# A change to a kernel

A Trainium2 kernel in Tile. Each change is traced through the code before it is run; then its result is given, and at the end why.

## The inputs

From the reference program:

~~~python
D_MODEL = 1024
BATCH = 1
SEQ = 1024
DEPTH = 2
CHUNK = 64
Q_BLOCK = 128
N_MIXERS = 2
N_A = (DEPTH + 1) // 2
N_B = DEPTH // 2
MLA_HEADS = 8
MLA_NOPE = 128
MLA_ROPE = 64
MLA_V = 128
MLA_Q_RANK = 384
MLA_KV_RANK = 256
MLA_IN = MLA_Q_RANK + MLA_KV_RANK + MLA_ROPE
ROPE_THETA = 10000.0
DIFF_HEADS = 8
DIFF_HEAD_DIM = 64
DIFF_V = 2 * DIFF_HEAD_DIM
DIFF_IN = 3 * DIFF_HEADS * 2 * DIFF_HEAD_DIM
D_FF = -(-8 * D_MODEL // (3 * 256)) * 256
ALPHA = (2 * DEPTH) ** 0.25
BETA = (8 * DEPTH) ** -0.25
LN_EPS = 1e-5
RMS_EPS = 1e-6
NEG_BIG = -1e30
kernel_name = "hybrid_mla_diffattn_deepnorm_encoder"
_drawn_inputs = setup_inputs
def setup_inputs(seed: int = 0) -> dict:
    key = jax.random.key(seed)
    ks = jax.random.split(key, 24)
    n = jax.random.normal
    f = jnp.float32
    d = D_MODEL
    return {
        "x": n(ks[0], (BATCH, SEQ, d), f),
        "mla_w_in": n(ks[1], (N_A, d, MLA_IN), f) * d ** -0.5,
        "mla_g_q": 1.0 + 0.02 * n(ks[2], (N_A, MLA_Q_RANK), f),
        "mla_g_kv": 1.0 + 0.02 * n(ks[3], (N_A, MLA_KV_RANK), f),
        "mla_w_uq": n(ks[4], (N_A, MLA_Q_RANK, MLA_HEADS * (MLA_NOPE + MLA_ROPE)), f) * MLA_Q_RANK ** -0.5,
        "mla_w_ukv": n(ks[5], (N_A, MLA_KV_RANK, MLA_HEADS * (MLA_NOPE + MLA_V)), f) * MLA_KV_RANK ** -0.5,
        "mla_w_o": n(ks[6], (N_A, MLA_HEADS * MLA_V, d), f) * (MLA_HEADS * MLA_V) ** -0.5 * BETA,
        "diff_w_in": n(ks[7], (N_B, d, DIFF_IN), f) * d ** -0.5,
        "diff_lam_q1": 0.1 * n(ks[8], (N_B, DIFF_HEAD_DIM), f),
        "diff_lam_k1": 0.1 * n(ks[9], (N_B, DIFF_HEAD_DIM), f),
        "diff_lam_q2": 0.1 * n(ks[10], (N_B, DIFF_HEAD_DIM), f),
        "diff_lam_k2": 0.1 * n(ks[11], (N_B, DIFF_HEAD_DIM), f),
        "diff_g_sub": 1.0 + 0.02 * n(ks[12], (N_B, DIFF_V), f),
        "diff_w_o": n(ks[13], (N_B, DIFF_HEADS * DIFF_V, d), f) * (DIFF_HEADS * DIFF_V) ** -0.5 * BETA,
        "ln_mix_g": 1.0 + 0.02 * n(ks[14], (DEPTH, d), f),
        "ln_mix_b": 0.02 * n(ks[15], (DEPTH, d), f),
        "ffn_w_gu": n(ks[16], (DEPTH, d, 2 * D_FF), f) * d ** -0.5,
        "ffn_w_down": n(ks[17], (DEPTH, D_FF, d), f) * D_FF ** -0.5 * BETA,
        "ln_ffn_g": 1.0 + 0.02 * n(ks[18], (DEPTH, d), f),
        "ln_ffn_b": 0.02 * n(ks[19], (DEPTH, d), f),
    }
def setup_inputs(seed=0):
    import zlib
    import numpy as np
    out = dict(_drawn_inputs(seed))
    spreads = {}
    factors = {'mla_g_q': 8.0, 'mla_g_kv': 8.0, 'diff_lam_k1': 8.0, 'diff_lam_q2': 8.0, 'diff_g_sub': 8.0}
    for name, (base, spread) in spreads.items():
        noise = np.random.default_rng([zlib.crc32(name.encode()), seed]).standard_normal(out[name].shape)
        drawn = base * np.exp(spread * noise) if base else spread * noise
        out[name] = __import__('jax').numpy.asarray(drawn.astype(out[name].dtype))
    for name, factor in factors.items():
        out[name] = (out[name] * factor).astype(out[name].dtype)
    return out
~~~

## The kernel

This version passes the check below. Parts that the changes do not touch are left out, as marked.

~~~python
import itertools
import math
from contextlib import ExitStack
import concourse.bass as bass
import concourse.tile as tile
from concourse import mybir
from concourse._compat import with_exitstack
F32 = mybir.dt.float32
F32R = mybir.dt.float32r
AF = mybir.ActivationFunctionType
ALU = mybir.AluOpType
PSUM = bass.MemoryType.PSUM
DRAM = bass.MemoryType.DRAM
P = 128
S = 1024
D = 1024
NTB = S // P
KD = D // P
H = 8
RQ = 384
RKV = 256
NQ = RQ // P
NKV = RKV // P
ROPE = 64
DFF = 2816
NFF = DFF // P
ALPHA = 4.0 ** 0.25
LN_EPS = 1e-5
RMS_EPS = 1e-6
MLA_SCALE = float(192.0 ** -0.5)
LAMBDA_INIT = 0.8 - 0.6 * math.exp(-0.3)
BIGF = 3.0e38
PS_BUFS = (4, 2, 2)
PS_BUFS_A = (2, 3, 3)
PS_BUFS_B = (3, 2, 2, 1)
LAST_ORDER = (6, 7, 4, 5, 2, 3, 0, 1)
@with_exitstack
def trunk(
    ctx: ExitStack,
    tc: tile.TileContext,
    x,
    xt_in,
    w_in_a,
    w_a1,
    w_a2,
    g_q,
    g_kv,
    w_o_a,
    w_b_qk,
    w_b_v,
    lam_q1,
    lam_k1,
    lam_q2,
    lam_k2,
    g_sub,
    w_o_b,
    ln_mix_g,
    ln_mix_b,
    w_gu,
    w_dn,
    ln_ffn_g,
    ln_ffn_b,
    c_ident,
    c_cos,
    c_sin,
    c_krope,
    c_bias_a,
    c_bias_b,
    out,
):
    nc = tc.nc
    V, A, G, T = nc.vector, nc.scalar, nc.gpsimd, nc.tensor
    cp = ctx.enter_context(tc.tile_pool(name="cp", bufs=1))
    sp = ctx.enter_context(tc.tile_pool(name="sp", bufs=8))
    ident = cp.tile([P, P], F32, tag="ident", name="ident")
    ones = cp.tile([P, P], F32, tag="ones", name="ones")
    cst = cp.tile([P, 48], F32, tag="cst", name="cst")
    edge = ctx.enter_context(tc.tile_pool(name="edge", bufs=1, side="right"))
    late = edge.tile([P, 504], F32, tag="edge", name="edge")
    wp = ctx.enter_context(tc.tile_pool(name="wp", bufs=3))
    big = ctx.enter_context(tc.tile_pool(name="big", bufs=5))
    ps, ps_bufs, ps_stack = None, None, None
    def banks(name, bufs):
        nonlocal ps, ps_bufs, ps_stack
        if ps_stack is not None:
            ps_stack.close()
        ps_stack, ps_bufs = ExitStack(), bufs
        ps = ps_stack.enter_context(tc.tile_pool(name=name, bufs=1, space=PSUM, reuse_waits="tile"))
    banks("ps0", PS_BUFS_A)
    dr = ctx.enter_context(tc.tile_pool(name="dr", bufs=1, space=DRAM))
    V.memset(ones, 1.0 / P)
    mhalf = cst[:, 0:2]
    V.memset(mhalf, -0.5)
    eps_rms = cst[:, 8:9]
    V.memset(eps_rms, RMS_EPS)
    def f32(t):
        return t.bitcast(F32)
    def big_tile(name, dt=F32R):
        return big.tile([P, 2, 1024], dt, tag="big", name=name)
    def ps_s(name):
        return ps.tile([P, 512], F32, tag="s", bufs=ps_bufs[0], name=name)
    def ps_m(name):
        return ps.tile([P, 512], F32, tag="m", bufs=ps_bufs[1], name=name)
    def ps_t(name):
        return ps.tile([P, 512], F32, tag="t", bufs=ps_bufs[2], name=name)
    def ps_o(name):
        return ps.tile([P, 512], F32, tag="o", bufs=ps_bufs[3], name=name) if len(ps_bufs) > 3 else ps_m(name)
    def spin(n, name):
        t = ps_s(name)
        for i in range(n):
            T.matmul(t[:, :P], ones, ones, start=True, stop=True)
    def small(name, n=1):
        return sp.tile([P, 2], F32, tag="small", name=name, bufs=22)[:, :n]
    newest = {}
    def load_w(src, cols, name, hi=None, lo=None, eng=None, raw=None, after=()):
        if raw is None:
            raw = wp.tile([P, 1024], F32, tag="wr", bufs=2, name=f"r_{name}")
        nc.sync.dma_start(raw[:, :cols], src)
        if hi is None:
            hi = wp.tile([P, 1024], F32R, tag="wh", name=f"h_{name}")
            lo = wp.tile([P, 1024], F32R, tag="wl", name=f"l_{name}")
        i = A.copy(hi[:, :cols], raw[:, :cols])
        j = (eng or G).tensor_tensor(lo[:, :cols], raw[:, :cols], f32(hi[:, :cols]), ALU.subtract)
        for k, key in zip((i, j), after):
            behind(k.ins, newest[key])
        return hi, lo
    def mm3(ps_out, pairs):
        n = len(pairs)
        for i, (lh, ll, rh, rl) in enumerate(pairs):
            T.matmul(ps_out, lh, rh, start=(i == 0), stop=False)
            T.matmul(ps_out, lh, rl, start=False, stop=False)
            T.matmul(ps_out, ll, rh, start=False, stop=(i == n - 1))
    def tr(ps_out, in_):
        T.transpose(ps_out, in_, ident)
    def bcast_row(pool, src, n, name, tag, eng=None):
        t = pool.tile([P, n], F32, tag=tag, name=name, bufs=1)
        (eng or nc.gpsimd).dma_start(t, src.partition_broadcast(P))
        return t
    def behind(i, j):
        tc.add_manual_dep(
            i, j.name,
            mybir.DependencyInfo(mybir.DependencyClass.NoSync, mybir.DependencyReason.DATA),
            reason="kept in program order",
        )
    def layer_norm(z, sums, junk, y, g, b, name, dst, n=1):
        nmu = small(f"nmu_{name}", 2)
        V.tensor_scalar(nmu[:, 0:1], sums[:, 0:1], sums[:, 1:2], -1.0 / (32 * D), ALU.add, ALU.mult)
# ... lines 148 to 166 left out
    def to_xT(y, xT, tb, name, where):
        hf, c = tb // 4, (tb % 4) * P
        for kq in range(0, KD, 4):
            pt = where[kq // 4](f"xTp_{name}_{kq}")
            for k in range(4):
                tr(pt[:, k * P:(k + 1) * P], y[:, (kq + k) * P:(kq + k + 1) * P])
            pv = pt.rearrange("p (k t) -> p k t", k=4)
            hi = xT[0][hf][:, kq:kq + 4, c:c + P]
            lo = xT[1][hf][:, kq:kq + 4, c:c + P]
            A.copy(hi, pv)
            V.tensor_tensor(lo, pv, f32(hi), ALU.subtract)
    def new_xT(pool, name):
        t = {
            (p, hf): pool.tile([P, KD, 512], F32R, tag=f"xT{p}{hf}", name=f"xT{p}{hf}_{name}")
            for hf in range(2) for p in range(2)
        }
        return [[t[p, hf] for hf in range(2)] for p in range(2)]
    def softmax_block(lp, q_pass, s_bias, i, scale, name):
# ... lines 185 to 187 left out
        l = lp.tile([P, 1024], F32, tag="l", name=f"l_{name}")
        mx = BIGF
        for b in range(nb):
            s = ps_s(f"s_{name}_{b}")
            ks = slice(b * w, (b + 1) * w)
            for j, (lh, rh) in enumerate(q_pass):
                T.matmul(s[:, :w], lh, rh[:, ks], start=(j == 0), stop=(j == len(q_pass) - 1))
            bv = s_bias[:, 896 - P * i + b * w:896 - P * i + (b + 1) * w]
# ... lines 196 to 203 left out
    def transpose_block(ptp, pts, l, i, name):
        qc = (i % 2) * P
        for jq in range(i // 4 + 1):
# ... lines 207 to 211 left out
            for jp in range(2 * jq, 2 * jq + (nj + 1) // 2):
                n = min(2, i + 1 - 2 * jp)
                if i % 2 == 0:
                    pts[jp] = tuple(
                        ptp.tile([P, 2, 256], F32R, tag=f"pt{c}", name=f"pt{c}_{name}_{jp}") for c in "hl"
                    )
                src = pt[:, (jp % 2) * 256:(jp % 2) * 256 + n * P].rearrange("p (j q) -> p j q", j=n)
                hv, lv = (t[:, :n, qc:qc + P] for t in pts[jp])
                newest["hi"] = A.copy(hv, src).ins
                newest["lo"] = V.tensor_tensor(lv, src, f32(hv), ALU.subtract).ins
    def pv_group(pts, g, v_of, name):
        po = ps_o(f"o_{name}")
        nj = 2 * g + 2
        for j in range(nj):
            hi, lo = pts[j // 2]
            vh, vl = v_of(j)
            c = slice(P, 256) if j == nj - 1 else slice(0, 256)
            first, last = j == 0, j == nj - 1
            for a, b, st, sp_ in ((vh, hi, first, False), (vh, lo, False, False), (vl, hi, False, last)):
                T.matmul(po[:, c], a, b[:, j % 2, c], start=st, stop=sp_, skip_group_check=True)
        return po
    def attention(score, turn, mix, fill, la, hp):
# ... lines 234 to 236 left out
        for b in range(la):
            score(*blocks[b])
        for b, (h, i) in enumerate(blocks):
            if b and i % 2 == 0:
                mix(blocks[b - 1][0], blocks[b - 1][1] // 2)
# ... lines 242 to 249 left out
    def out_proj(side, w_o, o_dram, x_src, x_dst, lng, lnb, xo):
        with tc.tile_pool(name="op0", bufs=2, side=side, reuse_waits="tile") as pool:
# ... lines 252 to 254 left out
            for h in range(H):
# ... lines 256 to 259 left out
                elif h == 6:
                    t = pool.tile([P, 2, D], F32R, tag=f"wo{h}", name=f"wo0_{h}", bufs=1)
# ... lines 262 to 264 left out
            for tb in LAST_ORDER:
                nm = f"a0_{tb}"
                of = pool.tile([P, H, P], F32, tag="of", name=f"of_{nm}", bufs=2)
                src = o_dram[tb // 2][:, :, (tb % 2) * P:(tb % 2) * P + P]
                nc.sync.dma_start(of, src.rearrange("h p q -> p h q"))
                ot = pool.tile([P, 2, D], F32R, tag="oh", name=f"oh_{nm}").rearrange("p a (h q) -> p a h q", h=H)
                oh, ol = ot[:, 0], ot[:, 1]
                for hs in (slice(0, 4), slice(4, 8)):
                    i = A.copy(oh[:, hs], of[:, hs])
                    j = V.tensor_tensor(ol[:, hs], of[:, hs], f32(oh[:, hs]), ALU.subtract)
                    if prev is None:
                        behind(i.ins, newest["hi"])
                        behind(j.ins, newest["lo"])
                zy = pool.tile([P, 2, D], F32, tag="zy", name=f"zy_{nm}")
                z, y = zy[:, 0], zy[:, 1]
                nc.sync.dma_start(z, x_src[tb * P:(tb + 1) * P, :])
                sums = small(f"sum_{nm}", 2)
                junk = []
                for nh in range(2):
                    c = slice(nh * 512, nh * 512 + 512)
                    m = (ps_m if nh == 0 else ps_t)(f"zp_{nm}_{nh}")
                    junk.append(m)
                    mm3(m, [(oh[:, h, :], ol[:, h, :], wo[h][0][:, c], wo[h][1][:, c]) for h in range(H)])
# ... lines 288 to 290 left out
                if tb == LAST_ORDER[-1]:
                    y = big_tile(f"y_{nm}", F32)[:, 0]
                layer_norm(z, sums, junk, y, g, b, nm, x_dst[tb * P:(tb + 1) * P, :])
                if prev is not None:
                    raw_x(prev[1], xo, prev[0], f"a0_{prev[0]}")
                prev = (tb, y)
        return lambda: raw_x(prev[1], xo, prev[0], f"a0_{prev[0]}")
    class OutProj:
        HEADS = H - 2
        def __init__(self, side, w_dr, o_dram, o_here, x_src, x_dst, scale):
            self.st = ExitStack()
            self.pool = self.st.enter_context(tc.tile_pool(name="op1", bufs=2, side=side, reuse_waits="tile"))
# ... lines 303 to 307 left out
            for h in range(H):
                if h < self.HEADS:
                    t = self.pool.tile([P, 2, D], F32R, tag=f"wo{h}", name=f"wo1_{h}", bufs=1)
                    nc.sync.dma_start(f32(t), w_dr[h])
                    self.wo.append((t[:, 0], t[:, 1]))
                else:
                    t = [wp.tile([P, D], F32R, tag=f"w{p}", name=f"w{p}o1_{h}") for p in "hl"]
# ... lines 315 to 317 left out
        def of(self, tb):
            nm, n = f"a1_{tb}", self.HEADS
            of = self.pool.tile([P, n, P], F32, tag="of", name=f"of_{nm}")
            src = self.o_dram[tb // 2][:n, :, (tb % 2) * P:(tb % 2) * P + P]
            nc.sync.dma_start(of, src.rearrange("h p q -> p h q"))
            first = tb in LAST_ORDER[:2]
            if tb == LAST_ORDER[0]:
                hl = [wp.tile([P, D], F32R, tag=f"w{p}", name=f"o{p}_{nm}") for p in "hl"]
            elif first:
                t = self.pool.tile([P, 2, D], F32R, tag="oh", name=f"oh_{nm}", bufs=1)
                hl = [t[:, p] for p in range(2)]
            else:
                t = big_tile(f"oh_{nm}")
                hl = [t[:, p] for p in range(2)]
            self.oh[tb] = [t.rearrange("p (h q) -> p h q", h=H) for t in hl]
            self.split(tb, slice(0, n), of)
            if first:
                z = wp.tile([P, D], F32, tag="wr", name=f"z_{nm}", bufs=2)
                self.z[tb] = (z, z)
            else:
                zy = big_tile(f"zy_{nm}", F32)
                self.z[tb] = (zy[:, 0], zy[:, 1])
            nc.sync.dma_start(self.z[tb][0], self.x_src[tb * P:(tb + 1) * P, :])
            self.sums[tb] = small(f"sum_{nm}", 2)
        def split(self, tb, hs, o):
            oh, ol = (t[:, hs] for t in self.oh[tb])
            A.activation(oh, o, AF.Copy, scale=self.scale)
            V.scalar_tensor_tensor(ol, o, self.scale, f32(oh), ALU.mult, ALU.subtract)
        def product(self, tb, nh, heads, stop):
# ... lines 347 to 352 left out
            for h in heads:
                for a, w in ((oh, 0), (oh, 1), (ol, 0)):
                    T.matmul(
                        m, a[:, h, :], self.wo[h][w][:, c], start=(start and h == heads[0] and a is oh and w == 0),
                        stop=(stop and h == heads[-1] and a is ol), skip_group_check=True,
                    )
        def added(self, tb, nh, scale, last):
            z, c = self.z[tb][0], slice(nh * 512, nh * 512 + 512)
            kw = {"accum_out": self.sums[tb][:, nh:nh + 1]} if last else {}
            V.scalar_tensor_tensor(z[:, c], z[:, c], scale, self.m[tb, nh], ALU.mult, ALU.add, **kw)
        def early(self, tb, heads):
            for nh in range(2):
                self.product(tb, nh, heads, heads[-1] == self.HEADS - 1)
            if heads[-1] == self.HEADS - 1:
                for nh in range(2):
                    self.added(tb, nh, ALPHA, False)
                    del self.m[tb, nh]
        def late(self, tb):
            self.split(tb, slice(self.HEADS, H), self.o_here(tb))
            first = tb in LAST_ORDER[:2]
            for nh in range(2):
                self.product(tb, nh, range(self.HEADS if first else 0, H), True)
                self.added(tb, nh, 1.0 if first else ALPHA, True)
        def rest(self, lng, lnb, xo):
            gb = big_tile("gb1", F32)
            for i, src in enumerate((lng, lnb)):
                nc.gpsimd.dma_start(gb[:, i], src.partition_broadcast(P))
            prev = None
            for tb in LAST_ORDER:
                if tb not in LAST_ORDER[:2]:
                    self.of(tb)
                if tb != LAST_ORDER[0]:
                    self.late(tb)
                z, y = self.z[tb]
                layer_norm(z, self.sums[tb], [self.m[tb, nh] for nh in range(2)], y, gb[:, 0], gb[:, 1],
# ... lines 388 to 393 left out
    def raw_x(y, xo, tb, name):
        c = slice((tb % 4) * P, (tb % 4) * P + P)
        for kh in range(2):
# ... lines 397 to 400 left out
            if tb >= 4:
                hi, lo = (t[:, :, c] for t in xo[kh, 0])
                A.copy(hi, pv)
                V.tensor_tensor(lo, pv, f32(hi), ALU.subtract)
                A.copy(xo["r", kh, 0][:, :, c], pv)
            elif kh == 0:
                V.tensor_tensor(xo["r", 0, 1][:, :, c], pv, xo["r", 0, 0][:, :, c], ALU.subtract)
            else:
                A.copy(xo["r", 1, 1][:, :, c], pv)
    def new_x(pools, name):
        xo = {}
        for kh in range(2):
            xo[kh, 0] = [
                pools[0].tile([P, 4, 512], F32R, tag=f"x{p}{kh}", name=f"x{p}{kh}_{name}", bufs=1) for p in "hl"
            ]
        for tag, pool, keys in (("ra", pools[1], ((1, 0), (1, 1))), ("rb", pools[2], ((0, 0), (0, 1)))):
            for kh, th in keys:
                xo["r", kh, th] = pool.tile([P, 4, 512], F32, tag=tag, name=f"xr{kh}{th}_{name}", bufs=2)
        return xo
    def split(dst, src, eng):
        hi, lo = dst
        A.copy(hi, src)
        eng.tensor_tensor(lo, src, f32(hi), ALU.subtract)
    turns = {"op": 0}
    def op_unit(src, eng, name, tags=("wh", "wl"), pool=None):
        tag = tags[turns["op"] % len(tags)]
        turns["op"] += 1
        where = wp if tag in ("wh", "wl") else pool
        t = where.tile([P, 2, 512], F32R, tag=tag, name=f"op_{name}", bufs=6 if pool is where else 3)
        split((t[:, 0], t[:, 1]), src, eng)
        return t
    def swap(side):
        return "left" if side == "right" else "right"
    def ffn(side, xo, xst, pending, layer, x_src, x_dst, lng, lnb, next_x):
        nm = f"f{layer}"
        h_dr = [dr.tile([7, P, 4, 512], F32, name=f"h_dr{layer}_{g}") for g in range(3)]
        xst[2].close()
        st = ExitStack()
        pool = st.enter_context(tc.tile_pool(name=f"ff{layer}", bufs=1, side=side, reuse_waits="tile"))
        pool4 = st.enter_context(tc.tile_pool(name=f"ft{layer}", bufs=1, side=swap(side), reuse_waits="tile"))
# ... lines 441 to 444 left out
        pg_dr = dr.tile([npre // 2, P, 4, 512], F32, name=f"pg_dr{layer}")
        def p1g0(n):
            t, i = (tmp[n], 2) if n in tmp and n > 1 else (pg[n // 2], 2 * (n % 2))
            return t[:, i], t[:, i + 1]
        def product(o, w, x, first):
            for k in range(4):
                kc = slice(k * P, (k + 1) * P)
                for a, b in ((0, 0), (0, 1), (1, 0)):
                    T.matmul(
                        o, w[:, a, kc], x[b][:, k, :], start=(first and k == 0 and (a, b) == (0, 0)),
                        stop=(k == 3 and a == 1), skip_group_check=True,
                    )
        def load(n):
            if n in r or n >= NFF:
                return
            r[n] = big_tile(f"gr{layer}_{n}", F32).rearrange("p a (b c) -> p (a b) c", b=2)
            nc.sync.dma_start(r[n], w_gu[layer, order[n]])
        def load_pre(n, eng):
            if n % 2 == 0:
                pg[n // 2] = big_tile(f"pg{layer}_{n}", F32).rearrange("p a (b c) -> p (a b) c", b=2)
            t = wp.tile([P, 2, 512], F32, tag="wr", name=f"gp{layer}_{n}", bufs=2)
            nc.sync.dma_start(t, w_gu[layer, order[n], :, :2])
            for i, pr in enumerate("12"):
                ops[n, pr] = op_unit(t[:, i], eng, f"gp{layer}_{n}_{pr}")
        begun = set()
        def prepare(n, pr):
# ... lines 471 to 483 left out
            if pr == "7":
                s3 = wp.tile([P, 2, 512], F32, tag="wr", name=f"s3_{layer}_{n}", bufs=2)[:, 0]
# ... lines 486 to 492 left out
        def consume(n, pr):
            w, nm_ = ops.pop((n, pr)), f"{layer}_{n}"
            if pr in "12":
                if pr == "1":
# ... lines 497 to 499 left out
                product(acc[n, "a"], w, xo["12".index(pr), 0], pr == "1")
                p1, g0 = p1g0(n)
                if pr == "1":
                    A.copy(p1, acc[n, "a"])
                else:
                    A.activation(g0, acc[n, "a"], AF.Silu)
                return
            if pr in "53":
# ... lines 508 to 519 left out
            u2, u3 = tmp[n][:, 0], tmp[n][:, 1]
            p1, g0 = p1g0(n)
            if pr == "6":
                V.tensor_tensor(u2, p1, acc[n, "b"], ALU.add)
# ... lines 524 to 535 left out
            if pr == ("4" if n < 2 else "3"):
                activations(n, u2, u3, p1, g0)
        def new_tmp(n):
            tmp[n] = pool_a.tile([P, 4, 512], F32, tag="ra", name=f"tmp{layer}_{n}", bufs=2)
            if 1 < n < npre:
                nc.sync.dma_start(tmp[n][:, 2:4], pg_dr[n // 2][:, 2 * (n % 2):2 * (n % 2) + 2])
        def activations(n, u2, u3, p1, g0):
            j, kh = n // 2, n % 2
            A.activation(u2, u2, AF.Silu)
            if kh == 0:
                hp[j] = big_tile(f"hp{layer}_{j}", F32).rearrange("p a (b c) -> p (a b) c", b=2)
            V.tensor_tensor(hp[j][:, kh], g0, p1, ALU.mult)
            V.tensor_tensor(hp[j][:, 3 - kh], u2, u3, ALU.mult)
            if kh:
# ... lines 550 to 558 left out
        def gates(n):
            for pr in "12":
                for i in (n, n + 1):
                    consume(i, pr)
            if n:
                nc.sync.dma_start(pg_dr[n // 2], pg[n // 2])
# ... lines 565 to 574 left out
        for key, where in (("t2", pool), ("t1", pool), ("b22", pool), ("t3", pool), ("t4", pool4)):
            xs[key] = [
                where.tile([P, 4, 512], F32R, tag=f"{key}{p}", name=f"{key}{p}_{nm}") for p in "hl"
            ]
        def part(key, k, src, eng):
            split([t[:, k] for t in xs[key]], src[:, k], eng)
        stream = [(n, pr) for n in range(2) for pr in "53"]
        for n in range(NFF):
            stream += [(n, pr) for pr in ("674" if n < 2 else "67543" if n < npre else "1627543")]
        ahead = 4
        def second(key, dst, a, b, eng):
            for k in range(4):
                V.tensor_tensor(dst[:, k], a[:, k], b[:, k], ALU.subtract)
                part(key, k, dst, eng)
# ... lines 589 to 604 left out
        for k in range(4):
            part("t4", k, r21, V)
        for i, u in enumerate(stream):
            if i + ahead < len(stream):
                prepare(*stream[i + ahead])
# ... lines 610 to 614 left out
        pool = st.enter_context(tc.tile_pool(name=f"fd{layer}", bufs=1, side=side, reuse_waits="tile"))
        stx = ExitStack()
        poolh = stx.enter_context(tc.tile_pool(name=f"fh{layer}", bufs=2, side=swap(side), reuse_waits="tile"))
        poolx = stx.enter_context(tc.tile_pool(name=f"fx{layer}", bufs=1, side=swap(side), reuse_waits="tile"))
# ... lines 619 to 622 left out
        tt = {
            j: poolx.tile([P, 2, 512], F32, tag=f"tt{j}", name=f"tt{layer}_{j}")
# ... lines 625 to 627 left out
        def load_down(dst, src):
            i = nc.sync.dma_start(dst, src).ins
            if in_order:
                behind(i, chain[-1])
            chain.append(i)
        def from_h(s, name, tags=tags):
            for gi, (j0, j1) in enumerate(groups):
                r = poolh.tile([P, 4, 512], F32, tag="rawh", name=f"rh{layer}_{name}_{gi}")
                load_down(r[:, :j1 - j0], h_dr[gi][s, :, :j1 - j0, :])
                for j in range(j0, j1):
                    yield op_unit(r[:, j - j0], V, f"h{layer}_{name}_{j}", tags, pool)
        def w_block(kh, cs, name):
            for gi, (j0, j1) in enumerate(groups):
                r = big_tile(f"rw{layer}_{name}_{gi}", F32).rearrange("p a (b c) -> p (a b) c", b=2)
                src = w_dn[layer, 11 * kh + j0:11 * kh + j1, :, cs].rearrange("f p c -> p f c")
                load_down(r[:, :j1 - j0], src)
                for j in range(j0, j1):
                    yield r[:, j - j0]
        def unit(src, name, eng=G, tags=tags):
            return op_unit(src, eng, f"w{layer}_{name}", tags, pool)
        def b11():
            for j in range(11):
                load_down(tt[j], w_dn[layer, j].rearrange("p (b c) -> p b c", b=2))
                yield unit(tt[j][:, 0], f"b11_{j}", V if j < early else G)
        def t1():
            for j in range(11):
                V.tensor_tensor(tt[j][:, 0], tt[j][:, 1], tt[j][:, 0], ALU.subtract)
                yield unit(tt[j][:, 0], f"t1_{j}")
        def t2():
            for j, r in enumerate(w_block(1, hi_half, "t2")):
                for i in range(2):
                    V.tensor_tensor(tt[j][:, i], r, tt[j][:, i], ALU.subtract)
                yield unit(tt[j][:, 0], f"t2_{j}")
        def t3():
            for j in range(11):
                yield unit(tt[j][:, 1], f"t3_{j}")
        def block(kh, cs, name):
            for j, r in enumerate(w_block(kh, cs, name)):
                yield unit(r, f"{name}_{j}")
        def t4():
            for j, r in enumerate(w_block(1, lo_half, "t4")):
                i = V.tensor_tensor(r, r, tt[j][:, 0], ALU.subtract).ins
                if j > 1:
                    behind(i, banks_read[-1])
                if next_x is not None:
                    yield unit(r, f"t4_{j}", G, ("o",))
                    continue
                t = poolx.tile([P, 2, 512], F32R, tag=f"tt{j}", name=f"wt4{layer}_{j}")
                split((t[:, 0], t[:, 1]), r, G)
                yield t
        def step(o, h, w, tb, first, last):
            c = slice(tb * P, (tb + 1) * P)
            for a, b_ in ((0, 0), (0, 1), (1, 0)):
                T.matmul(
                    o, h[:, a, c], w[:, b_], start=(first and (a, b_) == (0, 0)), stop=(last and a == 1),
                    skip_group_check=True,
                )
        def whole(o, hs, ws, first):
            for j, (h, w) in enumerate(zip(hs, ws)):
                for tb in range(4):
                    step(o[tb], h, w, tb, first and j == 0, j == 10)
        def rows(half, tb):
            return tb + 4 - 4 * half
        def added(half, cs, o, tb, acc=None, scale=1.0):
            n = rows(half, tb)
            banks_read.append(V.scalar_tensor_tensor(
                z[n][:, cs], z[n][:, cs], scale, o, ALU.mult, ALU.add,
                **({} if acc is None else {"accum_out": sums[n][:, acc:acc + 1]}),
            ).ins)
        def finish(tb, junk, y=None):
            y = z[tb] if y is None else y
            return layer_norm(z[tb], sums[tb], junk, y, g, b, f"{nm}_{tb}", x_dst[tb * P:(tb + 1) * P, :],
                              2 if next_x is None and tb == 3 else 1)
        def accumulators(name, tag):
            if tag == "x":
                return [ps_s(f"d{name}{layer}_{t}") for t in range(4)]
            return [(ps_m if t < 2 else ps_t)(f"d{name}{layer}_{t}") for t in range(4)]
        early = 3
        for tb in range(4):
            z[tb] = pool.tile([P, D], F32, tag="zd", name=f"z{layer}_{tb}", bufs=4)
# ... lines 708 to 710 left out
        x4, y4 = accumulators("x", "x"), accumulators("y", "y")
        whole(x4, hs, ws, True)
        for tb in range(4, 8):
            z[tb] = pool.tile([P, D], F32, tag="zu", name=f"z{layer}_{tb}", bufs=4)
        g = bcast_row(pool, lng, D, f"fg{layer}", "g")
        b = bcast_row(pool, lnb, D, f"fb{layer}", "b")
        in_order.append(True)
        hs = from_h(3, "5")
        hs = itertools.chain([next(hs)], hs)
# ... lines 720 to 722 left out
        for t in range(4):
            added(0, hi_half, x4[t], t, None, ALPHA)
            added(1, hi_half, x4[t], t, None, ALPHA)
            added(1, lo_half, x4[t], t, None, ALPHA)
        whole(y4, hs, t1(), True)
        for t in range(4):
            added(0, hi_half, y4[t], t)
# ... lines 730 to 733 left out
        y4 = accumulators("w", "y")
        whole(y4, from_h(4, "6"), t2(), True)
        for t in range(4):
            added(0, hi_half, y4[t], t)
        x4 = accumulators("v", "x")
        whole(x4, from_h(6, "3"), block(1, hi_half, "b22"), True)
        for t in range(4):
            added(0, hi_half, x4[t], t, 1)
# ... lines 742 to 745 left out
        def last(t):
            added(1, lo_half, y4[t], t, 0)
            finish(t, [y4[t], y4[t]])
# ... lines 749 to 763 left out
        else:
            gb = big_tile(f"gb_{nm}", F32)
            for i, src in enumerate((lng, lnb)):
                nc.gpsimd.dma_start(gb[:, i], src.partition_broadcast(P))
            whole(y4, from_h(2, "4", ("o",)), t4(), False)
            stx.close()
            new = next_x()
            with tc.high_priority(60):
                for t in range(4, 8):
                    to_xT(z[t], new, t, f"{nm}_{t}", (ps_s, ps_s))
            yb = [big_tile(f"y_{nm}_{i}", F32) for i in range(2)]
            junk = wp.tile([P, 2, 512], F32, tag="wr", name=f"junk_{nm}", bufs=2)
            for t in range(4):
# ... lines 777 to 779 left out
                )
                A.copy(y[:, hi_half], z[t][:, hi_half])
            for t in range(4):
                y = yb[t // 2][:, t % 2]
                normed.append(layer_norm(
                    y, sums[t], [junk[:, 0], junk[:, 1]], y, gb[:, 0], gb[:, 1], f"{nm}_{t}",
                    x_dst[t * P:(t + 1) * P, :],
                ))
                rest.append(lambda t=t, y=y: to_xT(y, new, t, f"{nm}_{t}", (ps_t, ps_s)))
        st.close()
        return new, rest, normed
    spin(8, "spin0")
    o_dr = [[dr.tile([H, P, 256], F32, name=f"o_dr{l}_{g}") for g in range(4)] for l in range(2)]
    zero_dr = dr.tile([P, 512], F32, name="zero_dr")
    wo_dr = [dr.tile([P, 2, D], F32, name=f"wo_dr{h}") for h in range(H)]
    xs_dr = [dr.tile([S, D], F32, name=f"xs_dr{l}") for l in range(3)]
    lat4 = [[big_tile(f"c{p}{hf}").rearrange("p a (b t) -> p (a b) t", b=2) for hf in range(2)] for p in range(2)]
    ast = ExitStack()
    krp = ast.enter_context(tc.tile_pool(name="krp", bufs=1))
    lat2 = [big_tile("ck_hi"), krp.tile([P, 2, S], F32R, tag="cklo", name="ck_lo")]
    kr1, kr2 = lat2[0][:, 1], lat2[1][:, 1]
    ba, cos, sin = (krp.tile([P, S], F32, tag=t, name=t) for t in ("ba", "cos", "sin"))
    def lat(p, k, t0, n):
        if k < 4:
            return lat4[p][t0 // 512][:, k, t0 % 512:t0 % 512 + n]
        return lat2[p][:, 0, t0:t0 + n]
    with tc.tile_pool(name="a0", bufs=2, side="right") as pool:
        xs, win = {}, []
        def load_x(tb, i=0, n=1):
            if tb not in xs:
                xs[tb] = (
                    pool.tile([P, D], F32R, tag="xh", name=f"xh{tb}", bufs=3),
                    pool.tile([P, D], F32R, tag="xl", name=f"xl{tb}", bufs=3),
                    pool.tile([P, D], F32, tag="x", name=f"x_{tb}", bufs=3),
                )
            xh, xl, xt = xs[tb]
            c = slice(i * D // n, (i + 1) * D // n)
            nc.sync.dma_start(xt[:, c], xt_in[tb, :, c])
            A.copy(xh[:, c], xt[:, c])
            V.tensor_tensor(xl[:, c], xt[:, c], f32(xh[:, c]), ALU.subtract)
        def load_w_in(k):
            hi = pool.tile([P, 704], F32R, tag=f"wih{k}", name=f"wih{k}", bufs=1)
            lo = pool.tile([P, 704], F32R, tag=f"wil{k}", name=f"wil{k}", bufs=1)
            raw = pool.tile([P, 704], F32, tag="wraw", name=f"wraw{k}", bufs=5)
            for c in (slice(0, 384), slice(384, 704)) if k == 0 else (slice(0, 704),):
                nc.sync.dma_start(raw[:, c], w_in_a[k][:, c])
                A.copy(hi[:, c], raw[:, c])
                (G if k > 2 and k % 2 else V).tensor_tensor(lo[:, c], raw[:, c], f32(hi[:, c]), ALU.subtract)
            win.append((hi, lo))
# ... lines 829 to 840 left out
        kt = pool.tile([P, NTB, P], F32, tag="kt", name="kt", bufs=1)
# ... lines 842 to 855 left out
        def latents(tb, hq, hk):
            junk = pool.tile([P, 384], F32, tag="junk", name=f"junk{tb}")
# ... lines 858 to 865 left out
            cn = pool.tile([P, 768], F32, tag="cn", name=f"cn{tb}")
            ra = pool.tile([P, 64], F32, tag="ra", name=f"ra{tb}")
            rb = pool.tile([P, 64], F32, tag="rb", name=f"rb{tb}")
# ... lines 869 to 876 left out
        def turn_c(tb, cn):
            hf, c, tcs = tb // 4, slice((tb % 4) * P, (tb % 4) * P + P), slice(tb * P, tb * P + P)
            for k0, nk, dst in ((0, 4, [t[hf][:, :, c] for t in lat4]), (4, 2, [t[:, :, tcs] for t in lat2])):
                pc = ps_s(f"cp{tb}_{k0}")
                for k in range(nk):
                    tr(pc[:, k * P:(k + 1) * P], cn[:, (k0 + k) * P:(k0 + k + 1) * P])
                src = pc[:, :nk * P].rearrange("p (k t) -> p k t", k=nk)
                A.copy(dst[0], src)
                V.tensor_tensor(dst[1], src, f32(dst[0]), ALU.subtract)
        done = []
# ... lines 887 to 900 left out
    nlam = cst[:, 24:25]
    lv = [late[:, 64 * i:64 * i + 64] for i in range(4)]
    dots = late[:, 256:258]
    def load_late():
        nc.sync.dma_start(gs, g_sub)
        for t, src in zip(lv, (lam_q1, lam_k1, lam_q2, lam_k2)):
            nc.sync.dma_start(t, src.partition_broadcast(P))
    def make_late():
        V.tensor_scalar(gs, gs, 1.0 - LAMBDA_INIT, None, ALU.mult)
        for i in range(2):
            V.tensor_tensor(lv[2 * i], lv[2 * i], lv[2 * i + 1], ALU.mult)
            V.tensor_reduce(dots[:, i:i + 1], lv[2 * i], mybir.AxisListType.X, ALU.add)
        A.activation(dots, dots, AF.Exp)
        V.tensor_tensor(nlam, dots[:, 1:2], dots[:, 0:1], ALU.subtract)
        V.tensor_scalar(nlam, nlam, -LAMBDA_INIT, None, ALU.add)
    with ast as st:
        pool = st.enter_context(tc.tile_pool(name="a1", bufs=2, reuse_waits="tile"))
        vp = st.enter_context(tc.tile_pool(name="a1v", bufs=12, side="right", reuse_waits="tile"))
        lp = st.enter_context(tc.tile_pool(name="a1l", bufs=4, side="right", reuse_waits="tile"))
        ptp = st.enter_context(tc.tile_pool(name="a1p", bufs=5, side="right", reuse_waits="tile"))
        vt, qr, qn, kn, wts, lt, pts = {}, {}, {}, {}, {}, {}, {}
        def q_rope(pr, hf):
# ... lines 923 to 930 left out
            ra = pool.tile([P, 512], F32, tag="qra", name=f"qra{pr}_{hf}", bufs=1)
            rb = pool.tile([P, 512], F32, tag="qrb", name=f"qrb{pr}_{hf}", bufs=1)
# ... lines 933 to 936 left out
            q0 = pool.tile([P, 512], F32R, tag="qr0", name=f"qr0_{pr}_{hf}", bufs=3)
            q1 = pool.tile([P, 512], F32R, tag="qr1", name=f"qr1_{pr}_{hf}", bufs=3)
            A.copy(q0[0:64, :], ra[0:64, :])
            V.tensor_tensor(q0[64:128, :], ra[0:64, :], f32(q0[0:64, :]), ALU.subtract)
            A.copy(q1[64:128, :], ra[64:128, :])
            V.tensor_tensor(q1[0:64, :], ra[64:128, :], f32(q1[64:128, :]), ALU.subtract)
            qr[2 * pr, hf] = q0
            qr[2 * pr + 1, hf] = q1
        def values(pr, tb):
# ... lines 946 to 952 left out
            vh = vp.tile([P, 256], F32R, tag="vh", name=f"vh{pr}_{tb}")
            vl = vp.tile([P, 256], F32R, tag="vl", name=f"vl{pr}_{tb}")
            A.copy(vh, m[:, :256])
            V.tensor_tensor(vl, m[:, :256], f32(vh), ALU.subtract)
            vt[pr, tb] = (vh, vl)
        def q_nope(h, hf):
# ... lines 959 to 965 left out
            qh = pool.tile([P, 512], F32R, tag="qh", name=f"qh{h}_{hf}", bufs=3)
            ql = pool.tile([P, 512], F32R, tag="ql", name=f"ql{h}_{hf}", bufs=3)
            A.copy(qh, m)
            V.tensor_tensor(ql, m, f32(qh), ALU.subtract)
            qn[h, hf] = (qh, ql)
        def k_nope(h, hf):
            wh, wl = wts["h", h]
            if hf == 0:
                kn[h] = tuple(pool.tile([P, S], F32R, tag=f"kn{p}", name=f"kn{p}_{h}") for p in range(2))
            kh, kl = kn[h]
            t0 = hf * 512
            hs = slice(t0, t0 + 512)
            m = ps_m(f"kn{h}_{hf}")
            mm3(m, [(wh[:, (3 + k) * P:(4 + k) * P], wl[:, (3 + k) * P:(4 + k) * P],
                     lat(0, NQ + k, t0, 512), lat(1, NQ + k, t0, 512)) for k in range(NKV)])
            A.copy(kh[:, hs], m)
            V.tensor_tensor(kl[:, hs], m, f32(kh[:, hs]), ALU.subtract)
        def split_wo(h):
            for p, t in enumerate(load_w(w_o_b[h], 1024, f"pwo{h}")):
                nc.sync.dma_start(wo_dr[h][:, p], f32(t))
        def score_a(h, i):
            hf, c = i // 4, slice((i % 4) * P, (i % 4) * P + P)
            (qh, ql), (kh, kl), qq = qn[h, hf], kn[h], qr[h, hf]
            l, r = softmax_block(
                lp,
                [(qh[:, c], kh), (qh[:, c], kl), (ql[:, c], kh), (qq[:, c], kr1), (qq[:, c], kr2)],
                ba, i, MLA_SCALE, f"a{h}_{i}",
            )
            n = (i + 1) * P
            newest["scale"] = G.tensor_scalar(l[:, :n], l[:, :n], r, 1.0, ALU.mult, ALU.mult).ins
            lt[h, i] = l
        def turn_a(h, i):
            transpose_block(ptp, pts.setdefault((h, i // 2), {}), lt.pop((h, i)), i, f"a{h}_{i}")
        def mix_a(h, g):
            hc = slice((h % 2) * P, (h % 2) * P + P)
            po = pv_group(pts.pop((h, g)), g, lambda j: tuple(v[:, hc] for v in vt[h // 2, j]), f"a{h}_{g}")
            ob = vp.tile([P, 256], F32, tag="ob", name=f"ob{h}_{g}", bufs=2)
            A.copy(ob, po[:, :256])
            nc.sync.dma_start(o_dr[0][g][h], ob)
        fill = {}
        def at(slot, fn, *args):
            fill.setdefault(slot, []).append(lambda: fn(*args))
        for fn, args in ((q_rope, (0, 0)), (q_nope, (0, 0)), (k_nope, (0, 0))):
            at(-1, fn, *args)
        for slot, tbs in ((0, (0, 1)), (2, (2, 3)), (3, (4, 5)), (4, (6, 7))):
# ... lines 1011 to 1030 left out
        def store_zeros():
            t = wp.tile([P, 1024], F32R, tag="wl", name="zeros")
            A.copy(t[:, :512], ba[:, :512])
            nc.sync.dma_start(zero_dr, f32(t[:, :512]))
        at(14, store_zeros)
        attention(score_a, turn_a, mix_a, fill, 2, (0, 0))
    banks("ps2", PS_BUFS)
    def x_pools(name, side):
        stacks = [ExitStack() for _ in range(3)]
        pools = [
            x.enter_context(tc.tile_pool(name=f"{n}{name}", bufs=1, side=side, reuse_waits="tile"))
            for x, n in zip(stacks, ("xo", "xa", "xb"))
        ]
        return new_x(pools, name), stacks + [pools[1]]
    xst, wts = ExitStack(), {}
    def next_x():
        pool = xst.enter_context(tc.tile_pool(name="xp0", bufs=1, side="right", reuse_waits="tile"))
        wts["v", 0] = [load_w(w_b_v[0, kh], 1024, f"wbv0_{kh}") for kh in range(2)]
        return new_xT(pool, "f0")
# ... lines 1050 to 1053 left out
    with ExitStack() as st:
        lp = st.enter_context(tc.tile_pool(name="b1l", bufs=5, reuse_waits="tile"))
        pool = st.enter_context(tc.tile_pool(name="b1", bufs=2, reuse_waits="tile"))
        ptp = st.enter_context(tc.tile_pool(name="b1p", bufs=4, reuse_waits="tile"))
        bb = pool.tile([P, S], F32, tag="bb", name="bb", bufs=1)
        nc.sync.dma_start(bb, c_bias_b)
        vt, lt, pts, sqs, q_slot = {}, {}, {}, {}, {}
        qt = [big_tile(f"bq{j}") for j in range(2)]
        kt = [big_tile(f"bk{j}") for j in range(2)]
        ob = big_tile("bo", F32)
        q_hi = [qt[0][:, 0], qt[0][:, 1], qt[1][:, 0]]
        q_lo = [qt[1][:, 1]] + [pool.tile([P, S], F32R, tag=f"ql{j}", name=f"ql{j}", bufs=1) for j in range(2)]
# ... lines 1066 to 1069 left out
        def values_b(pr, tb):
# ... lines 1071 to 1081 left out
            vh = pool.tile([P, 256], F32R, tag="vh", name=f"bvh{pr}_{tb}", bufs=10)
            vl = pool.tile([P, 256], F32R, tag="vl", name=f"bvl{pr}_{tb}", bufs=10)
            i = A.copy(vh, m[:, :256])
            j = V.tensor_tensor(vl, m[:, :256], f32(vh), ALU.subtract)
            vt[pr, tb] = (vh, vl)
            return i.ins, j.ins
        def proj_b(h, which, hf):
            if (which, h) not in wts:
                wts[which, h] = load_w(w_b_qk[h, which], 1024, f"wb{h}_{which}")
            wh, wl = wts[which, h]
            hs = slice(hf * 512, hf * 512 + 512)
            m = ps_m(f"bp{h}_{which}_{hf}")
            mm3(m, [(wh[:, k * P:k * P + P], wl[:, k * P:k * P + P], xT[0][hf][:, k, :], xT[1][hf][:, k, :])
                    for k in range(KD)])
            sc = float(2.0 ** (h + 1) / 8.0)
            if which == 0:
                j = 2 * h + (hf if h < H - 1 else 1 - hf)
                q2, ql = q_slot[h, hf] = q_hi[j % 3], q_lo[j % 3]
                for mp in range(2):
                    a = slice(mp * 64, mp * 64 + 64)
                    b = slice(64 - mp * 64, 128 - mp * 64)
                    qh = q2[:, mp * 512:mp * 512 + 512]
                    A.activation(qh[a], m[a, :], AF.Copy, scale=sc)
                    V.scalar_tensor_tensor(
                        ql[a, mp * 512:mp * 512 + 512], m[a, :], sc, f32(qh[a]), ALU.mult, ALU.subtract
                    )
                    nc.gpsimd.dma_start(qh[b], qh[a])
            else:
                for mp in range(2):
                    a = slice(mp * 64, mp * 64 + 64)
                    b = slice(64 - mp * 64, 128 - mp * 64)
                    k = kt[h % 2][:, mp]
                    A.copy(k[a, hs], m[a, :])
                    V.tensor_tensor(k[b, hs], m[a, :], f32(k[a, hs]), ALU.subtract)
        def score_b(h, i):
            c = slice((i % 4) * P, (i % 4) * P + P)
            n = (i + 1) * P
            (q2, ql), k = q_slot[h, i // 4], kt[h % 2]
            (l0, r0), (l1, r1) = [
                softmax_block(
                    lp,
                    [(t[:, m * 512:m * 512 + 512][:, c], k[:, m]) for t in (q2, ql)],
                    bb, i, float(2.0 ** -(h + 1)), f"b{h}_{i}_{m}",
                )
                for m in range(2)
            ]
            G.tensor_scalar(l1[:, :n], l1[:, :n], r1, nlam, ALU.mult, ALU.mult)
            V.scalar_tensor_tensor(l0[:, :n], l0[:, :n], r0, l1[:, :n], ALU.mult, ALU.add)
            lt[h, i] = l0
        def turn_b(h, i):
            transpose_block(ptp, pts.setdefault((h, i // 2), {}), lt.pop((h, i)), i, f"b{h}_{i}")
        def mix_b(h, g):
            hc = slice((h % 2) * P, (h % 2) * P + P)
            po = pv_group(pts.pop((h, g)), g, lambda j: tuple(v[:, hc] for v in vt[h // 2, j]), f"b{h}_{g}")
            V.tensor_copy(o_rows(h, g), po[:, :256])
        def o_rows(h, g, n=1):
            return ob[:, h % 2, g * 256:(g + n) * 256]
        def last_rows(tb):
            return ob[:, :, tb * P:(tb + 1) * P]
        def norm_b(h, g0=0, g1=4):
            t = lp.tile([P, S], F32, tag="l", name=f"sq{h}_{g0}")
            sqs[h, g0] = [(t[:, (g - g0) * 256:min(g + 2, g1) * 256 - g0 * 256],
                           o_rows(h, g, min(2, g1 - g))) for g in range(g0, g1, 2)]
            for sq, o in sqs[h, g0]:
                A.activation(sq, o, AF.Square)
        def norm_b2(h, g0=0, g1=4):
            parts = []
            for i, (sq, o) in enumerate(sqs.pop((h, g0))):
                m = ps_s(f"ms{h}_{g0}_{i}")[:, :sq.shape[1]]
                T.matmul(m, ones, sq, start=True, stop=True)
                parts.append((sq, o, m))
            for r, _, m in parts:
                A.activation(r, m, AF.Ln, bias=eps_rms, scale=1.0)
            for r, o, _ in parts:
                A.activation(r, r, AF.Exp, scale=-0.5)
                G.tensor_tensor(o, o, r, ALU.mult)
            if h < H - 2:
                for g in range(g0, g1):
                    nc.sync.dma_start(o_dr[1][g][h], o_rows(h, g))
        fill = {}
        def at(slot, fn, *args):
            fill.setdefault(slot, []).append(lambda: fn(*args))
        def table():
            tc.keep_in_program_order(A.add_instruction(mybir.InstLoadActFuncSet(
                name=nc.get_next_instruction_name(), act_func_set_id=6, engine=mybir.EngineType.Activation)))
        def first_values():
            for tb in range(4, 8):
                out_of_banks = values_b(0, tb)
                if tb < 7:
                    for i, j in zip(normed[tb - 3], out_of_banks):
                        behind(i, j)
        at(-1, first_values)
        at(-1, rest[0])
        at(-1, proj_b, 0, 0, 1)
        for tb in range(4):
            for fn in rest[tb + 1:tb + 2]:
                at(-1, fn)
            at(-1, values_b, 0, tb)
        at(-1, proj_b, 0, 0, 0)
        at(-1, proj_b, 0, 1, 0)
        at(-1, proj_b, 0, 1, 1)
        at(-1, table)
        for h in range(1, H):
            b = 8 * (h - 1)
            for j, slot in enumerate((2, 3, 5, 6) if h < H - 1 else (1, 2, 3, 5)):
                at(b + slot, proj_b, h, j // 2, j % 2 if h < H - 1 else 1 - j % 2)
            if h % 2 == 0:
                for slot, tb in ((1, 0), (3, 1), (6, 2), (7, 3), (8, 4), (9, 5), (10, 6), (13, 7)):
                    at(b + slot, values_b, h // 2, tb)
        for h in range(H - 1):
            at(8 * h + 9, norm_b, h)
            at(8 * h + 10, norm_b2, h)
        at(8 * H - 6, norm_b, H - 1, 3, 4)
        at(8 * H - 5, norm_b2, H - 1, 3, 4)
        at(8 * H - 4, norm_b, H - 1, 2, 3)
        at(8 * H - 3, norm_b2, H - 1, 2, 3)
        first, second = LAST_ORDER[:2]
        proj = []
        def begin_out():
            xst.close()
            proj.append(OutProj("right", wo_dr, o_dr[1], last_rows, xs_dr[1], xs_dr[2], gs))
        b = 8 * (H - 1) - 2
        at(b, begin_out)
        for slot, what, args in (
            (2, "early", (first, (0, 1))), (3, "early", (first, (2, 3))), (4, "early", (first, (4, 5))),
            (6, "early", (second, (0, 1, 2))), (7, "early", (second, (3, 4, 5))),
            (9, "late", (first,)),
        ):
            at(b + slot, lambda what, *a: getattr(proj[0], what)(*a), what, *args)
# ... lines 1211 to 1218 left out
def kernel(**inputs):
# ... lines 1220 to 1224 left out
    def cc(v):
        return np.ascontiguousarray(v)
# ... lines 1227 to 1288 left out
    for name, v in arrays.items():
        v = cc(v)
        dram[f"in_{name}"] = v
        args.append(nc.dram_tensor(f"in_{name}", v.shape, mybir.dt.from_np(v.dtype), kind="ExternalInput").ap())
    args.append(nc.dram_tensor("out_0_dram", (S, D), F32, kind="ExternalOutput").ap())
    with tile.TileContext(nc, schedule_with_timeline_sim=True) as tc:
        trunk(tc, *args)
    r = run_bass_kernel_spmd(nc, [dram], core_ids=[0])
    return r.results[0]["out_0_dram"].reshape(1, S, D)
~~~

## The check

Each version is built for the chip and then run in the instruction-level simulator with its race detector on. The run must end, and the outputs must be finite and agree with the reference within bounds. A version can fail by a data race, a semaphore race, a deadlock, NaN or inf, wrong values, a read of memory that it has not written, or a refusal by the build. The simulator fills memory that was never written with NaN and refuses most reads of bytes that still belong to an earlier tile. Tile gives a tile its slot at its first write; tiles of one tag take their slots in the order in which the code first writes them, while other ready work may be reordered; a deadlock over slots is found when the kernel is built. The race detector takes semaphore waits and drains, with what follows from them, as order. Queue order serves between TensorE's matmuls and transposes, except in the row-tile case below; on another engine it does not order a compute instruction's write after an earlier compute instruction's read, whatever the distance. It also counts as data races, when nothing orders them, two engines on one PSUM bank and 32-partition quadrant, reads included; two matmuls from different row tiles of one tiling mode into one bank and quadrant; and two Pool instructions in which different Q7 cores both read or both write the same 16 partitions, the cores being counted from each operand's start partition. A wait on an engine's compute instruction covers its earlier compute instructions. Most reads of SBUF or PSUM bytes last written under another tensor's name are refused, padding included.

## Change 1, to the kernel above

~~~diff
--- before.py
+++ after.py
@@ -76,7 +76,8 @@
     ones = cp.tile([P, P], F32, tag="ones", name="ones")
     cst = cp.tile([P, 48], F32, tag="cst", name="cst")
     edge = ctx.enter_context(tc.tile_pool(name="edge", bufs=1, side="right"))
-    late = edge.tile([P, 504], F32, tag="edge", name="edge")
+    late = edge.tile([P, 376], F32, tag="edge", name="edge")
+    ones_r = edge.tile([P, P], F32R, tag="ones_r", name="ones_r")
     wp = ctx.enter_context(tc.tile_pool(name="wp", bufs=3))
     big = ctx.enter_context(tc.tile_pool(name="big", bufs=5))
     ps, ps_bufs, ps_stack = None, None, None
@@ -89,6 +90,7 @@
     banks("ps0", PS_BUFS_A)
     dr = ctx.enter_context(tc.tile_pool(name="dr", bufs=1, space=DRAM))
     V.memset(ones, 1.0 / P)
+    A.copy(ones_r, ones)
     mhalf = cst[:, 0:2]
     V.memset(mhalf, -0.5)
     eps_rms = cst[:, 8:9]
@@ -1142,13 +1144,22 @@
             t = lp.tile([P, S], F32, tag="l", name=f"sq{h}_{g0}")
             sqs[h, g0] = [(t[:, (g - g0) * 256:min(g + 2, g1) * 256 - g0 * 256],
                            o_rows(h, g, min(2, g1 - g))) for g in range(g0, g1, 2)]
-            for sq, o in sqs[h, g0]:
+            for i, (sq, o) in enumerate(sqs[h, g0]):
                 A.activation(sq, o, AF.Square)
+                nm = f"sp{h}_{g0}_{i}"
+                if h < H - 2:
+                    u = wp.tile([P, 2, 512], F32R, tag="wr", name=nm, bufs=2)
+                else:
+                    u = lp.tile([P, S], F32R, tag="l", name=nm).rearrange("p (a c) -> p a c", a=2)
+                u = [u[:, j, :sq.shape[1]] for j in range(2)]
+                split(u, sq, V)
+                sqs[h, g0][i] = (sq, o, u)
         def norm_b2(h, g0=0, g1=4):
             parts = []
-            for i, (sq, o) in enumerate(sqs.pop((h, g0))):
+            for i, (sq, o, u) in enumerate(sqs.pop((h, g0))):
                 m = ps_s(f"ms{h}_{g0}_{i}")[:, :sq.shape[1]]
-                T.matmul(m, ones, sq, start=True, stop=True)
+                for j in range(2):
+                    T.matmul(m, ones_r, u[j], start=(j == 0), stop=(j == 1))
                 parts.append((sq, o, m))
             for r, _, m in parts:
                 A.activation(r, m, AF.Ln, bias=eps_rms, scale=1.0)
~~~

### Trace

1. Hunks, in order.
   - Pool `edge`: `late` goes from [P, 504] to [P, 376] F32, and a new tag `ones_r` [P, 128] F32R is added.
   - After `V.memset(ones, 1.0 / P)`, ScalarE writes `ones_r`.
   - `norm_b`: each `sq` is split into `u` (hi, lo). For h < 6, `u` sits in `wp` tag "wr" (2 slots). For h = 6 and 7 it sits in `lp` tag "l" (5 slots). The list entries become triples.
   - `norm_b2`: one F32 matmul becomes two F32R matmuls into the same "s" bank.

2. Does the space change? `late` was 504·4 = 2016 bytes. It is now 376·4 = 1504 bytes, and `ones_r` is 128·4 = 512, so the sum is 2016. 1504 is 47·32 and 512 is 16·32, so padding to 32 bytes adds nothing. [P, 2, 512] and [P, S] F32R are both 4096 bytes, the size that "wr" and "l" already have. Growth is zero.

3. Does anything index `late` above column 375? The printed uses are `lv` = columns 0..255 (last slice 192:256) and `dots` = 256:258. The line that defines `gs` is in the omitted 887-900. `gs` serves as a per-partition scale in `split`, which needs one column. Whether that column or another use lies above 375 cannot be read. Nothing printed does.

4. Is `ones_r` right and written before it is read? `A.copy(ones_r, ones)` follows the memset, and Tile orders ScalarE after VectorE. The value is 1/128 = 2^-7, a power of two, so rounding to F32R loses nothing. The tile lives in a bufs=1 pool that stays open for the whole kernel, under its own tag. The `ones` operand of `spin` is untouched.

5. Arithmetic: `split(u, sq, V)` gives hi = round(sq) and lo = sq − hi. The product is then ones_r·hi with start, plus ones_r·lo with stop. That is the mean of hi + lo over the partitions. Only the rounding of lo is lost, as in `mm3`, which additionally drops the lo·lo term. Both loops are `range(2)`: j=0 gives start=True, stop=False; j=1 gives start=False, stop=True. Both write the same columns of a bank this tile owns, so `first_mm` clears it and the second accumulates. Values agree.

6. Legality. Both matmul operands are F32R and both were produced as F32R by ScalarE or VectorE. Widths are 512 for h ≤ 6 and 256 for (7,3,4) and (7,2,3), at most one bank. The VectorE subtract has two SBUF inputs, `sq` and `f32(hi)`, both starting at partition 0, so no quadrant differs. `u[:, j, :sq.shape[1]]` is a list of two APs, and `hi, lo = dst` unpacks it. `sqs[h, g0][i] = ...` replaces list items without altering the length, and `norm_b2` unpacks triples. At 256 columns only those 256 are written and only those are read, so no unwritten byte is touched.

7. New hazards on `sq`. Formerly the matmul read it and then Ln overwrote it as `r`. Now ScalarE's copy and VectorE's subtract read it, and `A.activation(r, m, AF.Ln, ...)` writes it. The Ln depends on m, m on both matmuls, and those on both split halves, so the data chain itself places the write after both reads.

8. "wr" order for h = 0..5. Take h=0. At slot 9, `values_b(1, 0)` was added before `norm_b(0)`; any raw tiles it loads are released by A.copy and the G subtract. Then `norm_b(0)` takes both "wr" slots as u0 and u1. At slot 10, `proj_b(2, 0, 0)` was registered before `norm_b2(0)`, so `load_w` asks for a "wr" slot while both are held by tiles whose readers come later in the code. Is that a cycle?
   - The readers are `T.matmul(m, ones_r, u[j])` into tag "s". They need no "wr" tile, no result of `proj_b(2)` and no "m" bank.
   - Tag "s" tiles ahead of `ms0_0_0` are scores of blocks in head 1, whose projections sat at slots 2, 3, 5 and 6.
   
   The matmuls are therefore ready work that can pass the waiting load. They release u0 and then u1, and the raw load proceeds. The only cost is time.

9. The last "wr" head, h=5: `norm_b(5)` at slot 49 follows `proj_b(7, 0, 1)` in that slot, whose raw load precedes u0. `norm_b2(5)` is at slot 50, and `proj_b(7, 1, ...)` loads at 51. `begin_out` comes at slot 54. From there `of` gives z for the first two row blocks both "wr" slots for a long time, with u5 already released by its matmuls. Had h=6 used "wr" at slot 57 it would have met z; the branch `if h < H - 2` sends it to "l".

10. "l" order for h=6. `norm_b(6)` at slot 57 allocates sq, u0 and u1: three of five. `norm_b2(6)` is at slot 58. The worst case puts one score between them, since lines 242 to 249 are left out. With a look-ahead of 2 that is block 60, taking its two l tiles before the "s" tiles of `ms6`. The danger is that the score's "s" banks drain only into l tiles, l tiles wait for u, and u's matmul waits for an "s" bank.
   - Tag order: l0(59), l1(59), sq, u0, u1, l0(60), l1(60).
   - l1(59) frees at the combination in `score_b`. l0(57), l0(58) and l0(59) free at their turns.
   - Those turns need scores already done, "t" banks and pt tiles. Block 58's pt tiles need `mix_b(7, 3)`, which reads pts of blocks 56 and 57. None needs u or `ms6`.
   - After them sq, u0, u1, l0(60) and l1(60) are live: exactly five.
   
   The score finishes, its "s" banks free, `ms6` gets one, and u0 and u1 are released. The count fits with none to spare. A second score in between would also pass: l1(60) frees at the combination and l0(60) at its turn, unless that turn is held by something unseen.

11. Head 7: `norm_b(7, 3, 4)` has one entry (g = 3), so sq plus one u, two l tiles. With the next score's two that is four. (7,2,3) at slot 60 is the same, with `mix_b(7, 2)` before it. The remaining row blocks are handled in omitted lines 1211-1218. A call over two groups makes one entry of 512 columns, again two tiles.

12. Correction to step 10's scope: tag "m" and "t" holding by `early` (slots 56 to 61) depends on `product`, whose bank choice is left out. The change adds no holder of those tags, and `early` uses only heads 0 to 5 from DRAM, so it does not wait on `norm_b2(6)`.

13. ScalarE neighbours: the new A.copy sits among Square, Ln and Exp. The Trainium skill's page on activation LUTs says that copy is in every set, so no wrong table is read. No Pool instruction is added. PSUM banks are reached by the same engines as before, under the same tile tag.

14. Weighing. Values, dtypes, space and hazards close. The riskiest access is u1 in tag "l" at slot 57, closed by the turns of blocks 57 to 59, which release l tiles without needing `norm_b2(6)`. What stays open is a use of `late` above column 375 in unseen lines, and the exact slot order in `attention`. The forecast is a pass, with a deadlock over "l" as the likeliest failure.

Verdict before the run: it passes the check (chance of passing: 77 in 100).

### Result

The version passed the check.

## Why change 1 passed

A near version deadlocked:

~~~text
DeadlockException: Deadlock detected!
Tile of_a1_2_16023 (needed by I-16024, InstDMACopy from kernel.py::324) is waiting for a slot of tag 'of' of pool 'op1' (bufs=2); all of that tag's slots are held by of_a1_4_15841, of_a1_5_15932.
Tile sp6_0_0_15401 (needed by I-15402, InstTensorCopy from kernel.py::424) is waiting for a slot of tag 'wr' of pool 'wp' (bufs=2); all of that tag's slots are held by z_a1_6_15171, z_a1_7_15179.
Tile oh_a1_4_15843 (needed by I-15844, InstActivation from kernel.py::346) is waiting for a slot of tag 'big' of pool 'big' (bufs=5); all of that tag's slots are held by bk1_10192, bo_10193, bq0_10189, bq1_10190, gb1_15778.
[cut]
~~~

From that version to this one:

~~~diff
--- before.py
+++ after.py
@@ -1147,5 +1147,9 @@
             for i, (sq, o) in enumerate(sqs[h, g0]):
                 A.activation(sq, o, AF.Square)
-                u = wp.tile([P, 2, 512], F32R, tag="wr", name=f"sp{h}_{g0}_{i}", bufs=2)
+                nm = f"sp{h}_{g0}_{i}"
+                if h < H - 2:
+                    u = wp.tile([P, 2, 512], F32R, tag="wr", name=nm, bufs=2)
+                else:
+                    u = lp.tile([P, S], F32R, tag="l", name=nm).rearrange("p (a c) -> p a c", a=2)
                 u = [u[:, j, :sq.shape[1]] for j in range(2)]
                 split(u, sq, V)
~~~

The weak place is where the split copies of `norm_b` live once the last projection has begun. `begin_out` runs at slot 8·7 − 2 = 54. For the first two row blocks `of` takes `z = wp.tile([P, D], F32, tag="wr", name=f"z_{nm}", bufs=2)`, which is both "wr" slots. Each z stays live at least until its `layer_norm` in `rest`, after `late` has split `last_rows(tb)`, the rows of heads 6 and 7 in `ob`.

Head 6 reaches those rows through `norm_b` at slot 57 and `norm_b2` at 58, where `G.tensor_tensor(o, o, r, ALU.mult)` needs the matmul over `u`. With `u` in "wr", z waits for head 6 and head 6 waits for z. The near version's message shows this: `sp6_0_0_15401` waits for "wr", held by `z_a1_6_15171, z_a1_7_15179`. The "of" and "big" waits it lists are likely downstream of that cycle.

`if h < H - 2` keeps "wr" only for heads 0 to 5. The last of these, `norm_b(5)` at slot 49 and `norm_b2(5)` at 50, comes before slot 54. Heads 6 and 7 use `lp` tag "l" with 5 slots: sq, u0 and u1 for head 6, sq and one u per printed head 7 call. Those slots do not depend on z. The rule, that a tile waits for a slot at its first write while all of that tag's slots are held, comes from the check's text and the message.

The trace in hindsight. The forecast was right. Step 9 decided it: "Had h=6 used "wr" at slot 57 it would have met z" is what the near version's message prints, with both slots held by z tiles. Step 10 supplied the other half, three "l" tiles for head 6 against five slots. Step 11 does not mention that `norm_b(7, 3, 4)` shares slot 58 with `norm_b2(6)`; it is registered after it. Steps 10 and 11 took the look-ahead of 2 and the block order from left-out lines, so "exactly five" is a count on a guessed order. Step 3 left open a use of `late` above column 375, and step 10 the "l" slots; the pass settles both for the build and the simulator. Nothing about a chip run is settled (not run).

To carry over. When a new temporary borrows a shared tag, list the tiles that later take that tag's slots for a long time, and check whether their release depends on the result the temporary helps produce; test each loop trip on both sides of the point where they are taken.
